# A change to a kernel

A Trainium2 kernel in raw Bass. Each change is traced through the code before it is run; then its result is given, and at the end why.

## The inputs

From the reference program:

~~~python
D_MODEL = 1024
BATCH = 1
SEQ = 512
DEPTH = 2
GRID_W = 64
CTX_LEN = 256
N_MIXERS = 2
N_HEADS = 16
HEAD_DIM = D_MODEL // N_HEADS
NA_KH = 8
NA_KW = 16
SWA_KV_HEADS = 4
SWA_GROUP = N_HEADS // SWA_KV_HEADS
SWA_WINDOW = 128
SWA_BLOCK = 128
D_FF = 4 * D_MODEL
ROPE_BASE = 10000.0
NORM_EPS = 1e-6
NEG_INF = -1e30
N_NA_LAYERS = (DEPTH + 1) // 2
N_SWA_LAYERS = DEPTH // 2
EPS = 1e-6
DA_HEADS = 8
DA_QK_DIM = 64
DA_V_DIM = 2 * DA_QK_DIM
DA_WIDTH = DA_HEADS * DA_V_DIM
Q_BLOCK = 128
ML_HEADS = 4
ML_QK_DIM = 128
ML_V_DIM = 256
ML_WIDTH = ML_HEADS * ML_V_DIM
ML_CHUNK = 128
CONV_WIDTH = 4
SG_GROUPS = 8
SG_CHUNK = 128
SG_WIDTH = 2 * D_MODEL
SG_GROUP_DIM = SG_WIDTH // SG_GROUPS
EVEN_SIZES = (
    DA_HEADS * 2 * DA_QK_DIM,
    DA_HEADS * 2 * DA_QK_DIM,
    DA_WIDTH,
    DA_WIDTH,
    2 * ML_HEADS * ML_QK_DIM,
    ML_WIDTH,
    ML_HEADS,
    ML_HEADS,
    ML_WIDTH,
    ML_WIDTH,
)
EVEN_IN = sum(EVEN_SIZES)
ODD_SIZES = (SG_WIDTH, SG_WIDTH, SG_WIDTH)
def setup_inputs(seed=0):
    out = dict(first_inputs(seed))
    for name, value in second_inputs(seed + 1).items():
        if name != "x":
            out[name + "_2"] = value
    return out
def setup_inputs(seed=0):
    import zlib
    import numpy as np
    out = dict(_drawn_inputs(seed))
    spreads = {}
    factors = {'g_mix': 8.0,
     'g_mlp': 2.837,
     'na_q_gain': 8.0,
     'na_k_gain': 8.0,
     'na_rpb': 8.0,
     'swa_q_gain': 8.0,
     'swa_k_gain': 8.0,
     'swa_sink': 8.0,
     'l0_b_igate_2': 64.0,
     'l0_conv_b_2': 28.59,
     'l0_lambda_q1_2': 18.622,
     'l0_lambda_k1_2': 3.608,
     'l0_lambda_q2_2': 3.496,
     'l0_lambda_k2_2': 200.0,
     'l1_sg_norm_g_2': 29.44,
     'l0_pre_g_2': 3.869,
     'l0_b_fgate_2': 3.567,
     'l0_da_head_g_2': 8.0,
     'l0_ml_head_g_2': 8.0,
     'l0_post_g_2': 6.79,
     'l1_pre_g_2': 4.105,
     'l1_b_spatial_2': 7.535,
     'l1_post_g_2': 7.058}
    for name, (base, spread) in spreads.items():
        noise = np.random.default_rng([zlib.crc32(name.encode()), seed]).standard_normal(out[name].shape)
        drawn = base * np.exp(spread * noise) if base else spread * noise
        out[name] = __import__('jax').numpy.asarray(drawn.astype(out[name].dtype))
    for name, factor in factors.items():
        out[name] = (out[name] * factor).astype(out[name].dtype)
    return out
~~~

## The kernel

This version passes the check below. Parts that the changes do not touch are left out, as marked.

~~~python
from contextlib import ExitStack
import numpy as np
import concourse.bass as bass
from concourse import mybir
ALU = mybir.AluOpType
ACT = mybir.ActivationFunctionType
F32 = mybir.dt.float32
F32R = mybir.dt.float32r
AX_X = mybir.AxisListType.X
P = 128
DM = 1024
KT = DM // P
LAT = 512
CTX = 256
TOK = LAT + CTX
HEADS = 16
DH = 64
PAIRS = HEADS // 2
# ... lines 19 to 23 left out
GRID_H, LOC = 8, 256
# ... lines 25 to 53 left out
        self.sem, self.base = sem, CREDIT
    def plan(self, before=(), body=(), rounds=0, after=()):
# ... lines 56 to 60 left out
    def at(self, name, i=None, back=0):
        before, body, after = self.parts
        if name in before:
            return self.base + before.index(name) + 1
        if name in after:
            return self.base + len(before) + len(body) * self.rounds + after.index(name) + 1
        const = self.base + len(before) + body.index(name) + 1 - back * len(body)
        return i * len(body) + const
    def so_far(self, i=None):
        before, body, _ = self.parts
# ... lines 71 to 83 left out
        before, body, _ = self.parts
# ... lines 85 to 110 left out
def allocate(nc, ctx):
# ... lines 112 to 116 left out
    m.sem = sem
# ... lines 118 to 130 left out
    m.bank = ctx.enter_context(nc.psum_tensor("bank", [P, 8, 512], F32))
# ... lines 132 to 135 left out
    m.A, m.D, m.G, m.E = (Steps(sem(x)) for x in
                          ("scalar_steps", "vector_steps", "gpsimd_steps", "tensor_steps"))
    m.small_in = sem("small_in")
    m.stats_used = 0
    m.st_squared, m.st_added, m.st_summed, m.st_logged, m.st_rooted = (
        Count(sem("stats_" + x)) for x in ("squared", "added", "summed", "logged", "rooted"))
# ... lines 142 to 147 left out
    def spent(name, n):
        m.counted[name][1] += n
    m.shared, m.spent = shared, spent
# ... lines 151 to 177 left out
def split_hi(act, m, const, mult, i, width=CHUNK):
# ... lines 179 to 184 left out
        ins = eng.tensor_tensor(m.wl[:, s, w], m.raw[:, s, w], m.wh[:, s, w].bitcast(F32), ALU.subtract)
# ... lines 186 to 242 left out
class Stats:
# ... lines 244 to 270 left out
    def root(self, act, out):
        m = self.m
        act.wait_ge(*m.st_summed.at(self.n + 1))
        act.activation(self.rstd, out, ACT.Ln, bias=m.misc[:, 0:1], scale=1.0 / DM).then_inc(m.st_logged.sem)
        act.wait_ge(*m.st_logged.at(self.n + 1))
        act.activation(self.rstd, self.rstd, ACT.Exp, scale=-0.5).then_inc(m.st_rooted.sem)
# ... lines 277 to 281 left out
class Norm:
# ... lines 283 to 286 left out
    def act(self, act, second):
# ... lines 288 to 295 left out
        act.activation(self.rstd[:, :], m.lin[0][:, 0:tok], ACT.Ln, bias=m.misc[:, 0:1],
                       scale=1.0 / DM).then_inc(*A.mark("n_ln"))
        own(act, A)
        act.activation(self.rstd[:, :], self.rstd[:, :], ACT.Exp, scale=-0.5).then_inc(*A.mark("n_rs"))
# ... lines 300 to 312 left out
class Ahead:
    def __init__(self, m, first, second, slots):
# ... lines 315 to 317 left out
        for s in range(2):
            m.spent(f"ahead_in{s}", 16 * len(self.loads[s]))
        m.spent("ahead_hi", slots)
        m.spent("ahead_lo", slots)
# ... lines 322 to 342 left out
        ins = eng.tensor_tensor(m.wl[:, s, w], m.raw[:, s, w], m.wh[:, s, w].bitcast(F32), ALU.subtract)
# ... lines 344 to 353 left out
class Apply:
    def __init__(self, m, rstd, tok, gain, shift, tmp, by_columns=False):
# ... lines 356 to 359 left out
        for x in ("scaled", "high", "low"):
            m.spent("norm_" + x, len(self.items))
# ... lines 362 to 366 left out
    def act(self, act, first=0, last=None):
        m = self.m
        for n, (k, a, b, w) in list(enumerate(self.items))[first:last]:
# ... lines 370 to 372 left out
            else:
                ins = act.activation(m.uh[:, k, a:b], self.place(n), ACT.Identity, bias=self.shift(k, w))
# ... lines 375 to 426 left out
def prologue(nc, m):
    A, D, E = m.A, m.D, m.E
    FIRST = 8
    with ExitStack() as ctx:
# ... lines 431 to 445 left out
        with nc.Block() as block:
# ... lines 447 to 459 left out
            def _(act):
# ... lines 461 to 463 left out
                act.activation(sig[:, :], col(m, "cc"), ACT.Exp, scale=-1.0).then_inc(*A.mark("exp_c"))
# ... lines 465 to 468 left out
                act.activation(lam[:, :], m.bank[:, 5, 0:2], ACT.Exp).then_inc(*A.mark("exp_lam"))
# ... lines 470 to 494 left out
            def _(dve):
# ... lines 496 to 502 left out
                dve.reciprocal(sig[:, :], sig[:, :]).then_inc(*D.mark("sig2"))
# ... lines 504 to 563 left out
        m, at = self.m, self.step
# ... lines 565 to 908 left out
class Attention:
    def __init__(self, sb, m, units, s_sb, sink=None, kn="kn", v_step="e_v"):
        self.m, self.units, self.s_sb, self.sink, self.kn, self.v_step = m, units, s_sb, sink, kn, v_step
        n = len(units)
        self.n = n
        self.per = n // len({u["head"] for u in units})
# ... lines 915 to 919 left out
        for u in range(n):
# ... lines 921 to 927 left out
            e += [f"pt{u}"]
            self.order.append((f"pt{u}", (u + 1) % 2, "A"))
# ... lines 930 to 936 left out
    def near(self, u):
        return self.units[u]["near"]
# ... lines 939 to 949 left out
    def soft(self, act, i, u):
        m, A, st = self.m, self.m.A, self.stat[:, u, :]
        act.wait_ge(m.D.sem, m.D.at(("mn" if self.sink is not None else "m") + str(u), i))
        act.wait_ge(*self.two_back(m.E, "pt", u, i))
        own(act, A, i)
        if self.near(u):
            w = self.near(u)[1] - self.near(u)[0]
            act.activation(self.e[:, u % 2, LAT - w:LAT], self.s_sb[:, u % 2, 0:w], ACT.Exp, bias=st[:, 2:3],
                           accum_out=st[:, 3:4]).then_inc(*A.mark(f"xa{u}"))
        if self.sink is not None:
            act.activation(st[:, 6:7], self.sink(u), ACT.Exp, bias=st[:, 2:3]).then_inc(*A.mark(f"xs{u}"))
        act.activation(self.e[:, u % 2, LAT:TOK], m.lin[2 + u % 2][:, LAT:TOK], ACT.Exp, bias=st[:, 2:3],
                       accum_out=st[:, 4:5]).then_inc(*A.mark(f"x{u}"))
    def act(self, act, i, banks, pt_copies, y_rows, yh, y_tok, between):
        m, A = self.m, self.m.A
        self.soft(act, i, 0)
        for u in range(self.n):
            if u + 1 < self.n:
                self.soft(act, i, u + 1)
            act.wait_ge(m.E.sem, m.E.at(f"pt{u}", i))
            own(act, A, i)
            for dst, src in pt_copies(u, m.lin[banks.buffer(f"pt{u}")]):
# ... lines 972 to 984 left out
        bank, st = m.lin[2 + u % 2], self.stat[:, u, :]
# ... lines 986 to 1010 left out
    def normalise(self, dve, i, u):
        m, D, st = self.m, self.m.D, self.stat[:, u, :]
# ... lines 1013 to 1022 left out
        dve.reciprocal(st[:, 5:6], st[:, 4:5]).then_inc(*D.mark(f"r{u}"))
# ... lines 1024 to 1045 left out
        bank, near = m.lin[2 + u % 2], self.near(u)
# ... lines 1047 to 1051 left out
    def pe(self, pe, i, banks, query, keys, weigh):
# ... lines 1053 to 1055 left out
        for u in range(self.n):
# ... lines 1057 to 1059 left out
            freed = banks.freed(f"pt{u}", i)
# ... lines 1061 to 1064 left out
            out = m.lin[banks.buffer(f"pt{u}")]
            for n, c in enumerate(cols):
                ins = pe.transpose(out[:, n * P:n * P + P], self.e[:, u % 2, c:c + P], cst(m, "ident"))
            ins.then_inc(*m.E.mark(f"pt{u}"))
# ... lines 1069 to 1076 left out
        ins = dve.scalar_tensor_tensor(out=m.h[:, n, a:b], in0=m.lin[buffer][:, a:b],
                                       scalar=m.mod[:, layer, gate, n, w:w + 1], in1=m.h[:, n, a:b],
                                       op0=ALU.mult, op1=ALU.add)
    ins.then_inc(*m.D.mark(f"e_{name}"))
PER_UNIT = ("scored", "turned", "weighed", "maxed", "exped", "copied", "inverted", "normed")
class Count:
    def __init__(self, sem, base=0):
        self.sem, self.base = sem, base
    def at(self, n):
        return self.sem, self.base + n
# ... lines 1087 to 1098 left out
def na_stage(nc, m):
    A, D, E = m.A, m.D, m.E
    QK, NEAR = 3, 4
    with ExitStack() as ctx:
# ... lines 1103 to 1107 left out
        bias = sb("bias", [P, 2, 3, LAT])
        s_sb = sb("s", [P, 2, LOC])
        e = sb("e", [P, 2, LOC + CTX])
        pt = sb("pt", [P, 2, LOC + CTX])
        stat = sb("stat", [P, 2, 16])
        norm = Apply(m, m.rstd, TOK, lambda k, w: m.gsc[:, 0, 0, k, w:w + 1],
                     lambda k, w: m.mod[:, 0, 0, k, w:w + 1],
                     [pt[:, 0, :], pt[:, 1, :], s_sb[:, :, :].rearrange("p h n -> p (h n)")], by_columns=True)
        after = Stats(m, (qkn[:, 0, 0, :], qkn[:, 0, 1, :]), qkn[:, 1, 0, :], m.rstd[:, :])
# ... lines 1117 to 1123 left out
        scored, turned, weighed, maxed, exped, copied, inverted, normed = (m.shared(n) for n in PER_UNIT)
        max_parts, summed = count("max_parts"), count("summed")
# ... lines 1126 to 1140 left out
        for n, at in ((3, (1, 3)), (4, (7,)), (5, (9,)), (6, (12,)), (7, (14,)), (8, (17,)), (9, (19,)), (10, (22,)),
                      (11, (24,)), (12, (27,)), (13, (29,)), (14, (32, 33)), (15, (34, 36))):
# ... lines 1143 to 1162 left out
        use = {x: n for n, x in enumerate(order)}
        landings = {f: 16 * (sum(2 if g[0] != "qk" else 1 for g in fills[fill[f] % 2:fill[f] + 1:2])) for f in fills}
        groups = [(i, t) for i in range(PAIRS) for t in range(NEAR + 1)]
# ... lines 1166 to 1180 left out
        def bias_of(hd, t):
            a, b = NA_KEYS[1 if t == 2 else t]
            return bias[:, hd, (0, 1, 1, 2)[t], :].rearrange("p (r c) -> p c r", c=GRID_W)[:, a:b, :]
# ... lines 1184 to 1186 left out
        with nc.Block() as block:
            @block.sync
            def _(sp):
# ... lines 1190 to 1201 left out
                def load_bias(i, block, done):
                    for r in range(GRID_H):
                        c, o = ((0, 6 - r) if r < 7 else (GRID_W, 0))
                        c, o = c + (0, 16, 48)[block], o * GRID_W
                        sp.dma_start(bias[r:P:GRID_H, :, block, :],
# ... lines 1207 to 1227 left out
                for u in range(1, PAIRS * (NEAR + 1)):
                    i, t = groups[u]
# ... lines 1230 to 1258 left out
            def _(act):
# ... lines 1260 to 1273 left out
                def rstd(i, p):
                    n = use["qk", i, summed_sq[p]]
                    act.wait_ge(*lin.ready(n))
                    act.activation(sq[:, p, :], lin.out(n), ACT.Ln, bias=m.misc[:, 0:1],
                                   scale=1.0 / DH).then_inc(lin.free[n % 2].sem)
                    act.wait_ge(*lin.read(n))
                    act.activation(sq[:, p, :], sq[:, p, :], ACT.Exp, scale=-0.5).then_inc(rstd_done.sem)
# ... lines 1281 to 1295 left out
                def exps(G):
                    i, t = groups[G]
                    s, st = banks(G), stat[:, G % 2, :]
                    act.wait_ge(*maxed.at(G + 1))
                    if G:
                        act.wait_ge(*turned.at(G))
                    if t < NEAR:
                        for hd in range(2):
                            act.activation(e[:, hd, local(t)], s_sb[:, hd, local(t)], ACT.Exp,
                                           bias=st[:, 4 + hd:5 + hd], accum_out=st[:, 8 + hd:9 + hd])
                        for hd in range(2):
                            ins = act.activation(e[:, hd, LOC:LOC + CTX], s[:, hd, LOC:LOC + CTX], ACT.Exp,
                                                 bias=st[:, 4 + hd:5 + hd], accum_out=st[:, 10 + hd:11 + hd])
                    else:
                        for hd in range(2):
                            for c in range(2):
                                q = 2 * hd + c
                                ins = act.activation(e[:, hd, c * CTX:c * CTX + CTX],
                                                     s[:, hd, c * CTX:c * CTX + CTX], ACT.Exp,
                                                     bias=st[:, 4 + q:5 + q], accum_out=st[:, 8 + q:9 + q])
                    ins.then_inc(exped.sem)
                def copy(G):
                    i, t = groups[G]
                    act.wait_ge(*turned.at(G + 1))
                    if G:
                        act.wait_ge(*weighed.at(G))
                    act.activation(pt[:, :, :], banks(G), ACT.Copy).then_inc(copied.sem)
                def high_y(G):
                    i, t = groups[G]
                    act.wait_ge(*weighed.at(G + 1))
# ... lines 1326 to 1328 left out
                    else:
                        ins = act.activation(yh[:, i % 4, LAT:TOK], banks(G)[:, 0, 0:CTX], ACT.Copy)
# ... lines 1331 to 1345 left out
                for G, (i, t) in enumerate(groups):
                    j = i + 1
                    copy(G)
                    if G + 1 < len(groups):
# ... lines 1350 to 1377 left out
            def _(dve):
                def normalise_qk(i, p):
# ... lines 1380 to 1384 left out
                    else:
                        for x in range(2):
                            y, c = qk_part(i, p)[:, x, :], slice(x * CTX, x * CTX + CTX)
# ... lines 1388 to 1390 left out
                def maximum(G):
                    i, t = groups[G]
# ... lines 1393 to 1402 left out
                    if G:
                        dve.wait_ge(*exped.at(G))
                    dve.tensor_reduce(st[:, 2:4], s[:, :, LOC:LOC + CTX], AX_X, ALU.max, negate=True)
# ... lines 1406 to 1413 left out
                def normalise(G):
                    i, t = groups[G]
                    st = stat[:, G % 2, :]
                    dve.wait_ge(*exped.at(G + 1))
                    if t < NEAR:
                        dve.tensor_tensor(st[:, 8:10], st[:, 8:10], st[:, 10:12], ALU.add).then_inc(summed.sem)
                        dve.wait_ge(*summed.at(NEAR * i + t + 1))
                        dve.reciprocal(st[:, 12:14], st[:, 8:10]).then_inc(inverted.sem)
# ... lines 1422 to 1435 stand in the diff
                    if t < NEAR:
                        hi, lo = (grid(y[:, i % 4, 0:LAT])[:, :, 16 * t:16 * t + 16] for y in (yh, yl))
                        o = columns_as_rows(banks(G)[:, 0, 0:P])
                    else:
                        hi, lo = (y[:, i % 4, LAT:TOK] for y in (yh, yl))
                        o = banks(G)[:, 0, 0:CTX]
                    dve.tensor_tensor(lo, o, hi.bitcast(F32), ALU.subtract).then_inc(set_free.sem)
                def gated(j, x):
# ... lines 1444 to 1446 left out
                    for u in range(3):
# ... lines 1448 to 1454 left out
                        else:
                            for k in (2 * x, 2 * x + 1):
                                ins = dve.scalar_tensor_tensor(
                                    out=m.h[:, k, LAT:TOK], in0=lin.out(n)[:, k % 2 * CTX:k % 2 * CTX + CTX],
# ... lines 1459 to 1466 left out
                for G, (i, t) in enumerate(groups):
                    j = i + 1
                    if G + 1 < len(groups):
# ... lines 1470 to 1477 left out
                    if G + 1 < len(groups):
# ... lines 1479 to 1499 left out
            def _(pe):
# ... lines 1501 to 1517 left out
                def qk(i, p):
# ... lines 1519 to 1525 left out
                    for x in ((p,) if p < 2 else (0, 1)):
                        a, b = (0, LAT) if p < 2 else (LAT, TOK)
                        o = out if p < 2 else out[:, x * CTX:x * CTX + CTX]
# ... lines 1529 to 1553 left out
                def output(j, x):
# ... lines 1555 to 1560 left out
                    for u in range(3):
                        n = use["wo", j, 3 * x + u]
                        pe.wait_ge(*lin.before(n))
                        for k in ((2 * x + u,) if u < 2 else (2 * x, 2 * x + 1)):
                            a, b = (0, LAT) if u < 2 else (LAT, TOK)
                            o = lin.out(n) if u < 2 else lin.out(n)[:, k % 2 * CTX:k % 2 * CTX + CTX]
# ... lines 1567 to 1572 left out
                def scores(G):
                    i, t = groups[G]
# ... lines 1575 to 1580 left out
                    if t < NEAR:
                        c = slice(t * P, t * P + P)
                        a, b = (GRID_H * x for x in NA_KEYS[t])
                        for o, keys in ((local(t), slice(a, b)), (slice(LOC, LOC + CTX), slice(LAT, TOK))):
# ... lines 1585 to 1587 left out
                    else:
                        for c in range(2):
                            for hd in range(2):
                                r = half(hd)
                                ins = pe.matmul(s[:, hd, c * CTX:c * CTX + CTX], q[r, LAT + c * P:LAT + c * P + P],
                                                k[r, LAT:TOK], start=True, stop=True)
                    ins.then_inc(scored.sem)
# ... lines 1595 to 1602 stand in the diff
                            for x in (LOC, LOC + P):
                                ins = pe.transpose(s[:, hd, x:x + P], e[:, hd, x:x + P], cst(m, "ident"))
                        else:
                            for b in range(2):
                                for c in range(2):
                                    o = (2 * b + c) * P
                                    ins = pe.transpose(s[:, hd, o:o + P],
                                                       e[:, hd, c * CTX + b * P:c * CTX + b * P + P], cst(m, "ident"))
                    ins.then_inc(turned.sem)
                def weigh(G):
                    i, t = groups[G]
# ... lines 1614 to 1618 left out
                    if t < NEAR:
                        blocks = [(tile, keys) for _, tile, keys in LOCAL[t]] + [(4, WHOLE), (5, WHOLE)]
                        for b, (tile, keys) in enumerate(blocks):
                            for hd in range(2):
                                r = half(hd)
                                ins = pe.matmul(s[r, 0, 0:P], vp[keys, tile, r], pt[keys, hd, b * P:b * P + P],
                                                start=(b == 0), stop=(b == 3))
                    else:
                        for b in range(2):
                            for hd in range(2):
                                r = half(hd)
                                ins = pe.matmul(s[r, 0, 0:CTX], vp[:, 4 + b, r], pt[:, hd, b * CTX:b * CTX + CTX],
                                                start=(b == 0), stop=(b == 1))
                    ins.then_inc(weighed.sem)
# ... lines 1633 to 1641 left out
                for G, (i, t) in enumerate(groups):
                    j = i + 1
                    kind, x = beside.get(i, ("-", 0))
                    if G + 1 == len(groups):
# ... lines 1646 to 1679 left out
                    if G + 2 < len(groups):
                        scores(G + 2)
                for x in range(4):
                    output(3, x)
# ... lines 1684 to 1690 stand in the diff
    out = []
    for g in range(KV_HEADS):
        part = slice(g % 2 * DH, g % 2 * DH + DH)
        src = m.stream[at + 3 * g + 1, :, 0:KT * P].rearrange("p (k n) -> p k n", k=KT)[:, :, part]
        out.append((slice(g // 2 * KT * P, (g // 2 + 1) * KT * P), src, part))
    return out
def swa_stage(nc, m, rstd_u):
    A, D, E = m.A, m.D, m.E
    TILES, PRE = 4, N_ADA + 3 * PAIRS + 32
    with ExitStack() as ctx:
# ... lines 1701 to 1708 left out
        e = sb("e", [P, 2, 3 * P + 1 + CTX])
        pt = sb("pt", [P, 3, LAT])
        stat = sb("stat", [P, 2, 16])
        norm = Apply(m, rstd_u, TOK, lambda k, w: m.gsc[:, 1, 0, k, w:w + 1],
                     lambda k, w: m.mod[:, 1, 0, k, w:w + 1], [pt[:, n, :] for n in range(3)] + [e[:, n, 0:LAT] for n in range(2)])
        after = late_stats(m)
# ... lines 1715 to 1723 left out
        scored, turned, weighed, maxed, exped, copied, inverted, normed = (m.shared(n) for n in PER_UNIT)
        max_parts, summed = count("max_parts"), count("summed")
# ... lines 1726 to 1754 left out
        use = {x: n for n, x in enumerate(order)}
        landings, total = {}, [0, 0]
        for f in fills[2:]:
            total[slot[f]] += 16 * {"q": 1, "vv": 4, "wo": 1}[f[0]]
            landings[f] = total[slot[f]]
        units = [(i, t) for i in range(PAIRS) for t in range(TILES)]
# ... lines 1761 to 1765 left out
        def width(f, p):
            return CTX if f[0] == "kk" and p else LAT
# ... lines 1768 to 1782 left out
        def context_scores(s, t, hd):
            return s[:, hd, CTX:LAT] if near(t)[2] == CTX else s[:, 2, hd * CTX:hd * CTX + CTX]
        with nc.Block() as block:
# ... lines 1786 to 1820 left out
            def _(act):
# ... lines 1822 to 1835 left out
                def rstd(f, p):
# ... lines 1837 to 1839 left out
                    act.activation(t, lin.out(n)[:, 0:width(f, p)], ACT.Ln, bias=m.misc[:, 0:1], scale=1.0 / DH).then_inc(
                        lin.free[n % 2].sem)
                    act.wait_ge(*lin.read(n))
                    act.activation(t, t, ACT.Exp, scale=-0.5).then_inc(rstd_done.sem)
# ... lines 1844 to 1850 left out
                    act.wait_ge(*roped.at(2))
                    act.activation(v[:, 2 * p:2 * p + 2, :].rearrange("p t n -> p (t n)"), lin.out(n),
                                   ACT.Copy).then_inc(lin.free[n % 2].sem)
                def exps(G):
                    i, t = units[G]
# ... lines 1856 to 1880 stand in the diff
                    act.wait_ge(*weighed.at(G + 1))
                    act.activation(yh[:, i % 4, t * P:t * P + P], banks(G)[:, 2, 0:P], ACT.Copy).then_inc(y_high.sem)
                norm.act(act, 0, KT + 2)
                square(("q", 0), 0)
                square(("q", 0), 1)
# ... lines 1886 to 1898 left out
                for G, (i, t) in enumerate(units):
                    b = beside[i]
                    copy(G)
                    if G + 1 < len(units):
# ... lines 1903 to 1925 left out
            def _(dve):
# ... lines 1927 to 1941 left out
                    dve.wait_ge(*rstd_done.at(item[f] + 2))
                    dve.tensor_tensor(kt[:, 2 * j, LAT:TOK], x_of(f, 1), sq_of(f, 1), ALU.mult).then_inc(roped.sem)
                def maximum(G):
                    i, t = units[G]
# ... lines 1946 to 1952 stand in the diff
                        ins = dve.tensor_copy(s_sb[:, :, 3 * P], col(m, "sink")[:, 2 * i:2 * i + 2])
                    dve.wait_ge(*scored.at(G + 1))
                    c = s[:, 0:2, CTX:LAT] if w == CTX else s[:, 2, :].rearrange("p (h n) -> p h n", h=2)
                    dve.tensor_reduce(st[:, 2:4], c, AX_X, ALU.max, negate=True)
# ... lines 1957 to 1961 left out
                    ins.then_inc(max_parts.sem)
                    dve.wait_ge(*max_parts.at(G + 1))
                    dve.scalar_tensor_tensor(out=st[:, 4:6], in0=st[:, 0:2], scalar=-1.0, in1=st[:, 2:4],
                                             op0=ALU.mult, op1=ALU.min).then_inc(maxed.sem)
# ... lines 1966 to 1980 stand in the diff
                    dve.wait_ge(*y_high.at(G + 1))
                    dve.tensor_tensor(yl[:, i % 4, q], banks(G)[:, 2, 0:P], yh[:, i % 4, q].bitcast(F32),
                                      ALU.subtract).then_inc(set_free[G % 2].sem)
                def gated(j, k):
# ... lines 1985 to 1997 left out
                for G, (i, t) in enumerate(units):
                    b = beside[i]
                    if G + 1 < len(units):
# ... lines 2001 to 2009 left out
                    if G + 1 < len(units):
# ... lines 2011 to 2026 left out
            def _(pe):
# ... lines 2028 to 2081 left out
                def values(p):
# ... lines 2083 to 2088 left out
                    for a in range(2):
                        o = lin.out(n)[:, a * CTX:a * CTX + CTX].rearrange("p (g n) -> p g n", g=KV_HEADS)
# ... lines 2091 to 2109 left out
                def scores(G):
                    i, t = units[G]
# ... lines 2112 to 2121 left out
                    if w == CTX:
                        pe.matmul(context_scores(s, t, 0), q[A_, c], key_half(g, 0, slice(LAT, TOK)), start=True, stop=True)
                        pe.matmul(context_scores(s, t, 1), q[B_, c], key_half(g, 1, slice(LAT, TOK)), start=True,
                                  stop=True).then_inc(scored.sem)
                    else:
                        if G >= 2:
                            pe.wait_ge(*set_free[G % 2].at(G // 2))
                        pe.matmul(context_scores(s, t, 0), q[A_, c], key_half(g, 0, slice(LAT, TOK)), start=True,
                                  stop=True).then_inc(first_ctx.sem)
                        pe.wait_ge(*first_ctx.at(2 * i + (t == 2) + 1))
                        pe.matmul(context_scores(s, t, 1), q[B_, c], key_half(g, 1, slice(LAT, TOK)), start=True,
                                  stop=True).then_inc(scored.sem)
# ... lines 2134 to 2148 stand in the diff
                    a, b, w, _ = near(t)
                    pe.wait_ge(*copied.at(G + 1))
                    if w == CTX and G >= 2:
                        pe.wait_ge(*set_free[G % 2].at(G // 2))
                    if G == 0:
# ... lines 2154 to 2156 left out
                    for k in range(n + 2):
                        tile = a // P + k if k < n else 4 + k - n
                        for hd in range(2):
                            p = pt[:, hd, k * P:k * P + P] if k < n or w == CTX else pt[
                                :, 2, hd * CTX + (k - n) * P:hd * CTX + (k - n + 1) * P]
                            ins = pe.matmul(s[half(hd), 2, 0:P], v[:, tile, g * DH:g * DH + DH], p, start=(k == 0),
                                            stop=(k == n + 1))
                    ins.then_inc(weighed.sem)
# ... lines 2165 to 2180 left out
                for G, (i, t) in enumerate(units):
# ... lines 2182 to 2200 left out
                    if G + 2 < len(units):
                        scores(G + 2)
                for k in range(KT):
                    output(3, k)
# ... lines 2205 to 2211 stand in the diff
    dve.wait_ge(m.E.sem, m.E.at(name, i))
    own(dve, m.D, i)
    dve.tensor_tensor(m.y[:, n, :], m.lin[buffer][:, 0:LAT], m.y[:, n, :],
                      ALU.add).then_inc(*m.D.mark(f"e_{name}"))
def diff_stage(nc, m, rstd_u):
    A, D, E = m.A, m.D, m.E
    H, TILES, PRE = 8, 4, N_ADA + 3 * PAIRS + 32 + 3 * KV_HEADS + 32
    m.y = m.ctx.enter_context(nc.sbuf_tensor("y_sum", [P, KT, LAT], F32))
    with ExitStack() as ctx:
# ... lines 2221 to 2225 left out
        s_sb, e, pt = sb("s", [P, 2, LAT]), sb("e", [P, 2, LAT]), sb("pt", [P, LAT])
# ... lines 2227 to 2237 left out
        scored, turned, weighed, maxed, exped, copied, inverted, normed = (m.shared(n) for n in PER_UNIT)
# ... lines 2239 to 2272 left out
        use = {x: n for n, x in enumerate(order)}
        last_use = {"qk": lambda h: use["k", h], "vv": lambda j: use["vv", j, 1], "zz": lambda j: use["z", 2 * j + 1],
                    "wo": lambda j: use["wo", j, KT - 1]}
        landings, total = {}, [0, 0]
        for n, f in list(enumerate(fills))[2:]:
            total[n % 2] += 16 * (1 if f[0] == "qk" else 2)
            landings[f] = total[n % 2]
        units = [(i, t) for i in range(H) for t in range(TILES)]
# ... lines 2281 to 2288 left out
        with nc.Block() as block:
# ... lines 2290 to 2323 left out
            def _(act):
# ... lines 2325 to 2344 left out
                def gates(i):
# ... lines 2346 to 2349 left out
                    act.activation(gate[:, i % 2, :], lin.out(n), ACT.Exp, scale=-1.0).then_inc(gate_exp.sem)
                    act.activation(z[:, i % 2, :], lin.out(n), ACT.Copy).then_inc(lin.free[n % 2].sem)
                def exps(G):
                    i, t = units[G]
                    st, w = stat[:, G % 2, :], (t + 1) * P
                    act.wait_ge(*maxed.at(G + 1))
                    if G:
                        act.wait_ge(*turned.at(G))
                    for c in range(2):
                        ins = act.activation(e[:, c, 0:w], s_sb[:, c, 0:w], ACT.Exp, bias=st[:, 2 + c:3 + c],
                                             accum_out=st[:, 4 + c:5 + c])
                    ins.then_inc(exped.sem)
                def copy(G):
                    i, t = units[G]
                    act.wait_ge(*turned.at(G + 1))
                    if G:
                        act.wait_ge(*weighed.at(G))
                    act.activation(pt[:, 0:(t + 1) * P], banks(G)[:, 0, 0:(t + 1) * P], ACT.Copy).then_inc(copied.sem)
                def squares(i):
                    act.wait_ge(*weighed.at(TILES * i + TILES))
# ... lines 2370 to 2373 left out
                def rstd(i):
                    n = use["sum", i]
                    act.wait_ge(*lin.ready(n))
                    act.activation(sq[:, :], lin.out(n), ACT.Ln, bias=m.misc[:, 0:1],
                                   scale=1.0 / P).then_inc(lin.free[n % 2].sem)
                    act.wait_ge(*lin.read(n))
                    act.activation(sq[:, :], sq[:, :], ACT.Exp, scale=-0.5).then_inc(rstd_done.sem)
# ... lines 2381 to 2383 left out
                def inverse(i):
# ... lines 2385 to 2388 left out
                    act.activation(g, g, ACT.Exp, scale=-1.0).then_inc(gate_inv.sem)
# ... lines 2390 to 2397 left out
                for G, (i, t) in enumerate(units):
# ... lines 2399 to 2402 left out
                    if G + 1 < len(units):
                        exps(G + 1)
                    if i % 2 == 0:
# ... lines 2406 to 2416 left out
                        if t == 3:
                            inverse(i)
                            if i + 2 < H:
                                gates(i + 1)
                    else:
# ... lines 2422 to 2425 left out
                        if t == 1 and i + 1 < H:
                            inverse(i)
# ... lines 2428 to 2440 left out
                        if t == 3 and i + 1 == H:
                            inverse(i)
# ... lines 2443 to 2452 left out
            def _(dve):
                def maximum(G):
                    i, t = units[G]
                    s, st, w = banks(G), stat[:, G % 2, :], (t + 1) * P
                    dve.wait_ge(*scored.at(G + 1))
                    if G:
                        dve.wait_ge(*exped.at(G))
# ... lines 2460 to 2465 left out
                def combine(G):
                    i, t = units[G]
                    st, w = stat[:, G % 2, :], (t + 1) * P
                    dve.wait_ge(*exped.at(G + 1))
                    dve.reciprocal(st[:, 6:8], st[:, 4:6]).then_inc(inverted.sem)
                    dve.wait_ge(*inverted.at(G + 1))
# ... lines 2472 to 2474 left out
                    dve.scalar_tensor_tensor(out=e[:, 0, 0:w], in0=e[:, 1, 0:w], scalar=st[:, 5:6],
                                             in1=e[:, 0, 0:w], op0=ALU.mult, op1=ALU.add).then_inc(normed.sem)
# ... lines 2477 to 2509 left out
                for G, (i, t) in enumerate(units):
# ... lines 2511 to 2516 left out
                    if G + 1 < len(units):
# ... lines 2518 to 2549 left out
            def _(pe):
# ... lines 2551 to 2618 left out
                def scores(G):
                    i, t = units[G]
# ... lines 2621 to 2629 left out
                def turn(G):
                    i, t = units[G]
                    pe.wait_ge(*normed.at(G + 1))
                    for b in range(t + 1):
                        ins = pe.transpose(banks(G)[:, 0, b * P:b * P + P], e[:, 0, b * P:b * P + P], cst(m, "ident"))
                    ins.then_inc(turned.sem)
                def weigh(G):
                    i, t = units[G]
# ... lines 2638 to 2643 left out
                    for b in range(t + 1):
                        ins = pe.matmul(o_bank(i)[:, t * P:t * P + P], v[:, i // 2 % 2, b, i % 2 * P:i % 2 * P + P],
                                        pt[:, b * P:b * P + P], start=(b == 0), stop=(b == t))
                    ins.then_inc(weighed.sem)
# ... lines 2648 to 2653 left out
                for G, (i, t) in enumerate(units):
# ... lines 2655 to 2691 left out
                    if G + 2 < len(units):
# ... lines 2693 to 2700 left out
        for name in PER_UNIT:
            m.spent(name, len(units))
# ... lines 2703 to 2707 left out
def mlstm_stage(nc, m, loaded):
    A, D, E = m.A, m.D, m.E
    H, NC, PRE = 4, LAT // P, N_ADA + 3 * PAIRS + 32 + 3 * KV_HEADS + 32 + 24
    with ExitStack() as ctx:
# ... lines 2712 to 2778 left out
        use = {y: n for n, y in enumerate(order)}
# ... lines 2780 to 2786 left out
        with nc.Block() as block:
# ... lines 2788 to 2810 left out
            def _(act):
# ... lines 2812 to 2823 left out
                def qk_gate(i):
                    act.wait_ge(*conv.at(8 * i + 8))
                    act.activation(ez[:, :, :], qk[:, :, :], ACT.Exp, scale=-1.0).then_inc(qk_exp.sem)
                def inverse(t, added, logged, inverted, i):
# ... lines 2828 to 2830 left out
                    act.activation(t[:, :, :], t[:, :, :], ACT.Exp, scale=-1.0).then_inc(inverted.sem)
# ... lines 2832 to 2836 left out
                def o_gate(i, j):
# ... lines 2838 to 2841 left out
                    act.activation(so[:, j, :], lin.out(n), ACT.Exp, scale=-1.0).then_inc(lin.free[n % 8].sem)
                def z_gate(i, j):
# ... lines 2844 to 2847 left out
                    act.activation(sz[:, j, :], lin.out(n), ACT.Exp, scale=-1.0).then_inc(z_exp.sem)
                def inverse_half(j):
# ... lines 2850 to 2852 left out
                    act.activation(sz[:, j, :], sz[:, j, :], ACT.Exp, scale=-1.0).then_inc(z_inv.sem)
# ... lines 2854 to 2862 left out
                def weights(i):
# ... lines 2864 to 2867 left out
                    act.activation(em[:, :], lin.out(n), ACT.Exp, scale=-1.0).then_inc(lin.free[n % 8].sem)
                    act.wait_ge(*lin.read(use["R", i]))
                    for c in range(NC):
                        ins = act.activation(dm[:, c * P:c * P + P], dm[:, c * P:c * P + P], ACT.Exp,
                                             bias=cols[:, c, i:i + 1])
# ... lines 2873 to 2877 left out
                def root(i):
                    n = use["ss", i]
                    act.wait_ge(*lin.ready(n))
                    act.activation(rstd[:, :], lin.out(n), ACT.Ln, bias=m.misc[:, 0:1],
                                   scale=1.0 / (2 * P)).then_inc(lin.free[n % 8].sem)
                    act.wait_ge(*lin.read(n))
                    act.activation(rstd[:, :], rstd[:, :], ACT.Exp, scale=-0.5).then_inc(rstd_done.sem)
# ... lines 2885 to 2898 left out
                act.activation(gi, lin.out(n)[0:H, :], ACT.Identity, bias=col(m, "b_i")[0:H, :])
                act.activation(gf, lin.out(n)[32:32 + H, :], ACT.Identity, bias=col(m, "b_f")[0:H, :]).then_inc(
                    lin.free[n % 8].sem)
                act.wait_ge(D.sem, D.at("af"))
                act.activation(lf, lf, ACT.Exp, scale=-1.0).then_inc(*A.mark("e1"))
                own(act, A)
                act.activation(lf, lf, ACT.Ln, bias=m.misc[0:H, 1:2]).then_inc(*A.mark("ln1"))
# ... lines 2906 to 2908 left out
                inverse(ez, qk_add, qk_log, qk_inv, 0)
                high(3)
                act.wait_ge(D.sem, D.at("d2"))
                act.activation(row_d, row_d, ACT.Exp).then_inc(*A.mark("dec"))
                act.wait_ge(D.sem, D.at("iw1"))
                act.activation(row_w, row_w, ACT.Exp).then_inc(*A.mark("iw"))
                act.activation(gf, gf, ACT.Exp).then_inc(*A.mark("w"))
                for i in range(H):
# ... lines 2917 to 2921 left out
                    inverse(so, o_add, o_log, o_inv, i)
# ... lines 2923 to 2926 left out
                    if i + 1 < H:
                        if fill["z", i] + 2 < len(fills):
                            high(fill["z", i] + 2)
                        inverse(sz, z_add, z_log, z_inv, i)
# ... lines 2931 to 2946 left out
                    if i + 1 < H:
# ... lines 2948 to 2950 left out
                        inverse(ez, qk_add, qk_log, qk_inv, i + 1)
# ... lines 2952 to 2961 left out
            def _(dve):
# ... lines 2963 to 3039 left out
                def denominator(i):
# ... lines 3041 to 3048 left out
                    dve.reciprocal(den[:, :], den[:, :]).then_inc(den_inv.sem)
# ... lines 3050 to 3345 left out
        for s in range(2):
            m.spent(f"chunk_in{s}", 16 * len(range(2 + s, len(fills), 2)))
        for name in ("chunk_hi", "chunk_lo"):
            m.spent(name, len(fills) - 1)
        m.spent("lin_done", len(order) - 1)
        for b in range(8):
            m.spent(f"lin_free{b}", len(range(b, len(order) - 1, 8)))
        for name, n in (("small", 48), ("squared", H), ("rooted", H), ("z_act", 2 * H), ("y_done", H), ("y_high", H)):
            m.spent(name, n)
    finish_stage(m, 5 * H, 0)
    return post, coming
def odd_stage(nc, m, post0, first_fills, out):
    NC, G, GD, PRE = LAT // P, 8, 256, N_ADA + 3 * PAIRS + 32 + 3 * KV_HEADS + 32 + 24 + 20
    with ExitStack() as ctx:
        sb = scratch(nc, ctx, m)
        v, rv = sb("v", [P, NC, G * GD]), sb("rstd_v", [P, NC])
        part, total = sb("part", [P, G, NC]), sb("total", [P, NC])
# ... lines 3363 to 3395 left out
        use = {x: n for n, x in enumerate(order)}
# ... lines 3397 to 3405 left out
        with nc.Block() as block:
# ... lines 3407 to 3440 left out
            def _(act):
# ... lines 3442 to 3457 left out
                act.activation(rstd[:, :], lin.out(use["sum",]), ACT.Ln, bias=m.misc[:, 0:1],
                               scale=1.0 / DM).then_inc(lin.free[use["sum",] % 8].sem)
                act.wait_ge(*lin.read(use["sum",]))
                act.activation(rstd[:, :], rstd[:, :], ACT.Exp, scale=-0.5).then_inc(rooted.sem)
                act.preload_act_table_set(GELU_SET)
                act.wait_ge(*lin.read(use["columns",]))
                for h in range(G // 2):
# ... lines 3465 to 3475 left out
                    for g in (2 * h, 2 * h + 1):
                        if g:
                            act.wait_ge(*squared.at(KT + g))
                        for c in range(NC):
                            ins = act.activation(staged[:, c, :], v[:, c, g * GD:g * GD + GD], ACT.Square,
                                                 accum_out=part[:, g, c:c + 1])
# ... lines 3482 to 3484 left out
                act.activation(rv[:, :], total[:, :], ACT.Ln, bias=m.misc[:, 0:1],
                               scale=1.0 / (G * GD)).then_inc(rooted.sem)
                act.wait_ge(*rooted.at(2))
                act.activation(rv[:, :], rv[:, :], ACT.Exp, scale=-0.5).then_inc(rooted.sem)
# ... lines 3489 to 3511 left out
            def _(dve):
# ... lines 3513 to 3607 left out
                dve.tensor_reduce(total[:, :], part[:, :, :].rearrange("p g c -> p c g"), AX_X,
# ... lines 3609 to 3728 left out
def program(nc, ins, out):
    with ExitStack() as ctx:
# ... lines 3731 to 3733 left out
        with ExitStack() as first:
            m.rstd = first.enter_context(nc.sbuf_tensor("rstd_first", [P, TOK], F32))
            m.cc = first.enter_context(nc.sbuf_tensor("silu_c", [P, KT, 32], F32))
            m.part = first.enter_context(nc.sbuf_tensor("mod_part", [P, 2 * P], F32))
# ... lines 3738 to 3857 left out
    both = np.concatenate([full[:, :, 1:15], full[:, :, 0:14]], axis=1)
    return np.ascontiguousarray(both.reshape(HEADS, P, 14 * GRID_W), np.float32)
def kernel(**inputs):
# ... lines 3861 to 3866 left out
    for at, cols in ((0, w[:, 0:4]), (32, w[:, 4:8])):
        w_gate[:, :, at:at + 4] = cols.reshape(KT, P, 4).transpose(1, 0, 2)
    w_gate = w_gate.reshape(P, KT * P)
    arrays = {
# ... lines 3871 to 3874 left out
        "bias": bias_layout(x["na_rpb"]),
# ... lines 3876 to 3880 left out
    ins = [nc.dram_tensor(n, a.shape, mybir.dt.from_np(a.dtype), kind="ExternalInput").ap()
           for n, a in arrays.items()]
# ... lines 3883 to 3887 left out
~~~

## The check

Each version is built for the chip and then run in the instruction-level simulator with its race detector on. The run must end, and the outputs must be finite and agree with the reference within bounds. A version can fail by a data race, a semaphore race, a deadlock, NaN or inf, wrong values, a read of memory that it has not written, or a refusal by the build. The simulator fills memory that was never written with NaN and refuses most reads of bytes that still belong to an earlier tile. The race detector takes semaphore waits and drains, with what follows from them, as order. Queue order serves between TensorE's matmuls and transposes, except in the row-tile case below; on another engine it does not order a compute instruction's write after an earlier compute instruction's read, whatever the distance. It also counts as data races, when nothing orders them, two engines on one PSUM bank and 32-partition quadrant, reads included; two matmuls from different row tiles of one tiling mode into one bank and quadrant; and two Pool instructions in which different Q7 cores both read or both write the same 16 partitions, the cores being counted from each operand's start partition. A wait on an engine's compute instruction covers its earlier compute instructions. Most reads of SBUF or PSUM bytes last written under another tensor's name are refused, padding included.

## Change 1, to the kernel above

~~~diff
--- before.py
+++ after.py
@@ -1422,14 +1422,15 @@
                         dve.wait_ge(*inverted.at(G + 1))
                         for hd in range(2):
                             x = e[:, hd, local(t).start:LOC + CTX]
-                            ins = dve.tensor_scalar(x, x, st[:, 12 + hd:13 + hd], None, ALU.mult)
+                            dve.tensor_scalar(x, x, st[:, 12 + hd:13 + hd], None, ALU.mult).then_inc(normed.sem)
                     else:
                         dve.reciprocal(st[:, 12:16], st[:, 8:12]).then_inc(inverted.sem)
                         dve.wait_ge(*inverted.at(G + 1))
                         for q in range(4):
                             x = e[:, q // 2, q % 2 * CTX:q % 2 * CTX + CTX]
                             ins = dve.tensor_scalar(x, x, st[:, 12 + q:13 + q], None, ALU.mult)
-                    ins.then_inc(normed.sem)
+                            if q % 2:
+                                ins.then_inc(normed.sem)
                 def low_y(G):
                     i, t = groups[G]
                     dve.wait_ge(*y_high.at(G + 1))
@@ -1595,8 +1596,8 @@
                 def turn(G):
                     i, t = groups[G]
                     s = banks(G)
-                    pe.wait_ge(*normed.at(G + 1))
                     for hd in range(2):
+                        pe.wait_ge(*normed.at(2 * G + hd + 1))
                         if t < NEAR:
                             for b, ((x, y), _, _) in enumerate(LOCAL[t]):
                                 pe.transpose(s[0:y - x, hd, b * P:b * P + P], e[:, hd, x:y], cst(m, "ident"))
@@ -1684,7 +1685,7 @@
                 after.sum(pe, [(m.lin[1][:, a:b], lambda t, a=a, b=b: t[:, a:b]) for a, b, _ in spans(TOK)])
                 keep_busy(pe, m, m.bank[:, 4, :], 2)
         for name in PER_UNIT:
-            m.spent(name, len(groups))
+            m.spent(name, len(groups) * (2 if name == "normed" else 1))
     finish_stage(m, 3 * PAIRS, 0)
     return after
 def key_loads(m, at):
@@ -1856,25 +1857,26 @@
                     s, st, w = banks(G), stat[:, G % 2, :], near(t)[2]
                     act.wait_ge(*maxed.at(G + 1))
                     if G:
-                        act.wait_ge(*turned.at(G))
+                        act.wait_ge(*turned.at(2 * G))
                     for hd in range(2):
                         act.activation(e[:, hd, 3 * P - w:3 * P + 1], s_sb[:, hd, 3 * P - w:3 * P + 1], ACT.Exp,
                                        bias=st[:, 4 + hd:5 + hd], accum_out=st[:, 8 + hd:9 + hd])
-                    for hd in range(2):
-                        ins = act.activation(e[:, hd, 3 * P + 1:3 * P + 1 + CTX], context_scores(s, t, hd), ACT.Exp,
-                                             bias=st[:, 4 + hd:5 + hd], accum_out=st[:, 10 + hd:11 + hd])
-                    ins.then_inc(exped.sem)
+                        act.activation(e[:, hd, 3 * P + 1:3 * P + 1 + CTX], context_scores(s, t, hd), ACT.Exp,
+                                       bias=st[:, 4 + hd:5 + hd],
+                                       accum_out=st[:, 10 + hd:11 + hd]).then_inc(exped.sem)
                 def copy(G):
                     i, t = units[G]
                     s, w = banks(G), near(t)[2]
-                    act.wait_ge(*turned.at(G + 1))
-                    if G:
-                        act.wait_ge(*weighed.at(G))
-                    if w == CTX:
-                        ins = act.activation(pt[:, 0:2, :], s[:, 0:2, :], ACT.Copy)
-                    else:
-                        act.activation(pt[:, 0:2, 0:w], s[:, 0:2, 0:w], ACT.Copy)
-                        ins = act.activation(pt[:, 2, :], s[:, 2, :], ACT.Copy)
+                    for hd in range(2):
+                        act.wait_ge(*turned.at(2 * G + hd + 1))
+                        if G and hd == 0:
+                            act.wait_ge(*weighed.at(G))
+                        if w == CTX:
+                            ins = act.activation(pt[:, hd, :], s[:, hd, :], ACT.Copy)
+                        else:
+                            act.activation(pt[:, hd, 0:w], s[:, hd, 0:w], ACT.Copy)
+                            ins = act.activation(pt[:, 2, hd * CTX:hd * CTX + CTX], s[:, 2, hd * CTX:hd * CTX + CTX],
+                                                 ACT.Copy)
                     ins.then_inc(copied.sem)
                 def high_y(G):
                     i, t = units[G]
@@ -1946,7 +1948,7 @@
                     s, st = banks(G), stat[:, G % 2, :]
                     a, b, w, o = near(t)
                     if G:
-                        dve.wait_ge(*exped.at(G))
+                        dve.wait_ge(*exped.at(2 * G))
                     if G == 0:
                         dve.wait_ge(*roped.at(2))
                     if t == 0:
@@ -1966,15 +1968,15 @@
                 def normalise(G):
                     i, t = units[G]
                     st, w = stat[:, G % 2, :], near(t)[2]
-                    dve.wait_ge(*exped.at(G + 1))
-                    dve.tensor_tensor(st[:, 8:10], st[:, 8:10], st[:, 10:12], ALU.add).then_inc(summed.sem)
-                    dve.wait_ge(*summed.at(G + 1))
-                    dve.reciprocal(st[:, 12:14], st[:, 8:10]).then_inc(inverted.sem)
-                    dve.wait_ge(*inverted.at(G + 1))
                     for hd in range(2):
-                        y = e[:, hd, 3 * P - w:3 * P + 1 + CTX]
-                        ins = dve.tensor_scalar(y, y, st[:, 12 + hd:13 + hd], None, ALU.mult)
-                    ins.then_inc(normed.sem)
+                        n, y, total, inverse = 2 * G + hd + 1, e[:, hd, 3 * P - w:3 * P + 1 + CTX], 8 + hd, 12 + hd
+                        dve.wait_ge(*exped.at(n))
+                        dve.tensor_tensor(st[:, total:total + 1], st[:, total:total + 1], st[:, total + 2:total + 3],
+                                          ALU.add).then_inc(summed.sem)
+                        dve.wait_ge(*summed.at(n))
+                        dve.reciprocal(st[:, inverse:inverse + 1], st[:, total:total + 1]).then_inc(inverted.sem)
+                        dve.wait_ge(*inverted.at(n))
+                        dve.tensor_scalar(y, y, st[:, inverse:inverse + 1], None, ALU.mult).then_inc(normed.sem)
                 def low_y(G):
                     i, t = units[G]
                     q = slice(t * P, t * P + P)
@@ -2134,15 +2136,15 @@
                 def turn(G):
                     i, t = units[G]
                     s, w = banks(G), near(t)[2]
-                    pe.wait_ge(*normed.at(G + 1))
                     for hd in range(2):
+                        pe.wait_ge(*normed.at(2 * G + hd + 1))
                         for b in range(w // P):
                             pe.transpose(s[:, hd, b * P:b * P + P], e[:, hd, 3 * P - w + b * P:4 * P - w + b * P],
                                          cst(m, "ident"))
                         for b in range(2):
                             ins = pe.transpose(context_scores(s, t, hd)[:, b * P:b * P + P],
                                                e[:, hd, 3 * P + 1 + b * P:4 * P + 1 + b * P], cst(m, "ident"))
-                    ins.then_inc(turned.sem)
+                        ins.then_inc(turned.sem)
                 def weigh(G):
                     i, t = units[G]
                     s, g = banks(G), i // 2
@@ -2205,7 +2207,7 @@
                 after.sum(pe, [(m.bank[:, 2, :], lambda t: t)])
                 keep_busy(pe, m, m.bank[:, 3, :], 2)
         for name in PER_UNIT:
-            m.spent(name, len(units))
+            m.spent(name, len(units) * (2 if name in ("turned", "exped", "inverted", "normed") else 1))
     finish_stage(m, 3 * KV_HEADS, 0)
     return after
 def add_y(dve, m, buffer, n, name, i):
~~~

### Trace

1. Hunks in order.
   - NA `normalise`: `normed` is incremented per head (near: each `tensor_scalar`; far: after q=1 and q=3). Touches `e`, `stat`.
   - NA `turn`: the wait becomes `normed.at(2 * G + hd + 1)` inside the head loop.
   - NA `m.spent`: `normed` counts twice `len(groups)`.
   - SWA `exps`: the two head loops merge, `exped` is incremented per head, and the wait is `turned.at(2 * G)`.
   - SWA `copy`: split per head, reading `s[:, hd]` and half of `s[:, 2]`, writing `pt`.
   - SWA `maximum`: waits `exped.at(2 * G)`.
   - SWA `normalise`: add, reciprocal and scale per head, with `summed`, `inverted` and `normed` incremented per head.
   - SWA `turn`: `normed` wait and `turned` increment per head.
   - SWA `m.spent`: four names are doubled.

2. NA near groups. With G=0, the DVE scales head 0 (normed 1) and head 1 (normed 2); PE waits for 1, then 2. With G=1 the waits are 3 and 4; the last group, G=39, waits for 79 and 80. Head 0's transposes read only `e[:, 0, ...]`, finished by the first increment. They write `s[..., 0, ...]`. Could an engine still be reading that bank? The DVE passed `exped.at(G + 1)`, which the last activation of both heads raises, so all ACT reads of the scores are over. The DVE's remaining scale touches `e[:, 1]` and `stat`, both outside PSUM. The early start is covered by `dve.wait_ge(*exped.at(G + 1))`.

3. NA far group (t=4). The loop over q gives heads 0,0,1,1; `if q % 2` increments after q=1 and q=3. Head 0's transposes read `e[:, 0, c * CTX + b * P...]` for both c, written by q=0 and q=1. A wait on q=1's increment covers q=0 on the same engine. Two increments per group again, so 2G stays exact. `turned` and `exped` stay at one per NA group, matching their waits. `m.spent` gives 80 for `normed`, so the next stage's base agrees with the increments.

4. SWA counts. Units number 8 × 4 = 32. Per unit, `exped`, `inverted`, `normed` and `turned` each rise by 2, and the spent values are 64. `maximum(G)` waits for 2G: both heads of unit G-1. `exps(G)` waits `turned` 2G: both heads' transposes of G-1, so rewriting `e` is safe. G=0 skips the wait, G=1 waits for 2, G=31 waits for 62. `summed` is local and reaches 2G+hd+1, raised once per head before that wait. No end-of-stage accounting of it is printed. No printed wait exceeds its available increments, and no circular wait appears: turn head 0 needs scale 0, which needs exps head 0; head 1 follows the same chain.

5. SWA `stat` and `e` between heads. ACT for head 1 writes st columns 9 and 11 and `e[:, 1]`. The DVE for head 0 writes columns 8 and 12 and scales `e[:, 0]`. These are disjoint bytes. Each reciprocal waits on its add, and each scale waits on its reciprocal, as the Trainium skill's Vector page demands for a same-engine statistic used as a scalar operand. The new `[P, 1]` operands are fp32 in SBUF and legal.

6. SWA PSUM layout. `context_scores` returns `s[:, hd, CTX:LAT]` when the width is CTX, otherwise `s[:, 2, hd * CTX:hd * CTX + CTX]`. The last-axis size is 512 fp32, matching `m.bank` with `[P, 8, 512]`: one 2 KiB bank per middle index. The definition of `near` is not printed, but the else branches in `scores` carry a `first_ctx` count of `2 * i + (t == 2) + 1`, so that branch runs for t=1 and t=2, twice per pair. For those units head 0's context occupies columns 0..255 and head 1's columns 256..511 of the same bank. The Trainium skill's PSUM page says two engines on one bank and quadrant collide even on disjoint columns, so the split needs ordering between heads there.

7. Width-CTX units first (t=0, 3). Copy head 0 reads `s[:, 0, :]`; turn head 1 writes `s[:, 1, ...]`, a different bank. Exps head 1 reads `s[:, 1, CTX:LAT]`; turn head 0 writes bank 0. No shared bank occurs there. The one `weighed` wait at hd 0 precedes both `pt` writes.

8. Unit G=1, t=1. PE: `pe.wait_ge(*normed.at(3))`, transposes of head 0 into `s[:, 0, ...]` and `s[:, 2, 0:256]`, `turned` becomes 3; then `normed.at(4)`, transposes of head 1 into `s[:, 1, ...]` and `s[:, 2, 256:512]`, `turned` becomes 4. ACT in `copy(1)`: waits `turned.at(3)`, waits `weighed.at(1)`, then reads `s[:, 0, 0:w]` and `s[:, 2, 0:CTX]`; only afterwards waits `turned.at(4)`. Is the ACT read of `s[:, 2, 0:256]` ordered with PE's write of `s[:, 2, 256:512]`? PE's head 1 part waits solely on `normed` 4, which follows exps head 1 and the DVE scale, none of which wait on copy head 0. From the ACT side, `turned` 3 comes from head 0's transposes, before head 1's, and `weighed` 1 belongs to unit 0. Neither direction has an edge. Both accesses span all partitions, so every quadrant is shared. The former `act.wait_ge(*turned.at(G + 1))` covered both heads before any read; that cover is gone. This is a PSUM bank conflict, with both code paths printed in full.

9. A second pair of the same kind: exps head 1 reads `s[:, 2, 256:512]` while turn head 0, released by `normed` 2G+1, writes `s[:, 2, 0:256]`. For G=1 this might be ordered indirectly, because `scores(2)` waits on `set_free[0]` of unit 0, whose chain passes through `high_y(0)`. The place of that call relative to `exps(1)` in the ACT loop is not printed. For G=2 the next unit has width CTX and its printed score branch has no such wait. This pair is probable but rests on unseen lines; step 8 does not.

10. Remaining places. `weigh` waits `copied.at(G + 1)`, raised after head 1's last copy, so it sees all of `pt`. `high_y` and `low_y` keep their counts. Diff stage counts start from the spent totals, which agree for the PER_UNIT names.

11. Weighing. The NA half holds and the semaphore arithmetic agrees. The SWA split lets ACT read half of a shared bank while PE may write the other half, at every t=1 and t=2 unit, starting with unit 1. The detector works from order and not timing, so the pair should be reported on any schedule. Values should stay right in terms of bytes, and no hang or build refusal is seen ahead of it. The forecast is a data race on PSUM bank `s[:, 2, :]` in the SWA stage.

Verdict before the run: it fails with a data race (chance of passing: 4 in 100).

### Result

The version failed with a data race.

~~~text
PsumBankConflict: PSUM bank conflict (core 0): Activation READ(bank) and the earlier PE WRITE(bank) both use PSUM bank 7, partitions 0-31, and nothing orders them: the earlier instruction is PE instruction #6262 and engine Activation is only synchronized with PE instructions through #6257.
Prior Instruction I-10561 :  PE Matmult out=[dt.float32@bank_set+3968:[[4096, 128], [1, 128]]] in=[dt.float32@cst_sb_set:[[512, 128], [1, 128]], dt.float32@e_4_set+1154:[[1282, 128], [1, 128]]] start_tensor_calc=True stop_tensor_calc=True is_transpose=True tile_size=(128, 128) tile_position=(0, 0)  update:S[late_turned]++1
Current Instruction I-8749 : ACT Activation out=[dt.float32@pt_4_set+1024:[[1536, 128], [1, 256]]] in=[dt.float32@bank_set+3584:[[4096, 128], [1, 256]], 0, 1, 0] func=ActivationFunctionType.Copy 
~~~

## Trying a fix

Step 8 found this: offset 3584 opens bank 7, which ACT reads into `pt` +1024 (head 0); PE #6262 writes +3968, head 1's last context block. The repair needs `turned` 2G+2 before that read, and `exped` 2G+2 before head 0's context transposes (step 9).

~~~diff
--- before.py
+++ after.py
@@ -1875,7 +1875,7 @@
                             ins = act.activation(pt[:, hd, :], s[:, hd, :], ACT.Copy)
                         else:
-                            act.activation(pt[:, hd, 0:w], s[:, hd, 0:w], ACT.Copy)
-                            ins = act.activation(pt[:, 2, hd * CTX:hd * CTX + CTX], s[:, 2, hd * CTX:hd * CTX + CTX],
-                                                 ACT.Copy)
+                            ins = act.activation(pt[:, hd, 0:w], s[:, hd, 0:w], ACT.Copy)
+                            if hd:
+                                ins = act.activation(pt[:, 2, :], s[:, 2, :], ACT.Copy)
                     ins.then_inc(copied.sem)
                 def high_y(G):
@@ -2142,4 +2142,6 @@
                             pe.transpose(s[:, hd, b * P:b * P + P], e[:, hd, 3 * P - w + b * P:4 * P - w + b * P],
                                          cst(m, "ident"))
+                        if w != CTX and hd == 0:
+                            pe.wait_ge(*exped.at(2 * G + 2))
                         for b in range(2):
                             ins = pe.transpose(context_scores(s, t, hd)[:, b * P:b * P + P],
~~~

The whole of `s[:, 2, :]` is now read after both heads' transposes, and written only after both heads' exponentials. Banks 0 and 1 keep their split by head. No increment changes, so the spent totals stand. The new PE wait depends on `maxed` and the previous unit's `turned`, so no cycle is added. What remains is a left-out wait on a doubled count, or the accounting of `summed`, which the first fault could have hidden. Chance of passing: 86 in 100.

The patched version passed the check.

The pass confirms that ordering the reads of `s[:, 2, :]` after both heads' transposes removes the report; the patched version was not run on a chip. It cures the fault and keeps the per-head counts. In the units with t=1 and t=2 it gives up head 0's early context copy and any start of head 0's context transposes before head 1's exponentials. "The repair needs" overstates the `exped` 2G+2 wait: it rests on step 9's guess at left-out call order.

## Why change 1 failed

The deciding rule, one bank and quadrant for two engines at a time, disjoint columns included, stands in the check and in the Trainium skill's PSUM page. That page says the chip does not arbitrate, raises `PSUM_COLLISION` and mostly gives the reader wrong data, so an overlap would harm a chip run. Before the change, `act.wait_ge(*turned.at(G + 1))` covered both heads' transposes before any read.

The trace in hindsight. The forecast was right, by the real cause: step 8 named the read, the write and the missing edge, and step 6 supplied the shared bank.

On step 9's "This pair is probable": the failing run stopped at the other pair, and the patched version orders this one itself. The step looked only at `scores`. `low_y(G - 1)` waits for `y_high` G; if the DVE loop calls it before `normalise(G)` and the ACT loop calls `high_y(G - 1)` after `exps(G)`, which is likely but not printed, head 0's `normed` already follows head 1's exponentials, and the added PE wait is redundant.

Step 8's claim that nothing waits on head 0's copy also leaned on unprinted call order; the message confirms it. Step 4 left the accounting of `summed` open; the pass of the patched version settles it for the check.

To carry over. When a wait for a whole unit is split per head, list each PSUM bank and quadrant that both heads use. Order one engine's accesses there against another engine's, in either direction, even where the columns are disjoint. Here that means reading the shared bank only after the wait for the last head's write.
